# A change to a kernel

A Trainium2 kernel in raw Bass. Each change is traced through the code before it is run; then its result is given, and at the end why.

## The inputs

From the reference program:

~~~python
D_MODEL = 1024
BATCH = 1
SEQ = 256
DEPTH = 2
N_A = DEPTH // 2
N_B = DEPTH - N_A
D_FF = 2816
D_RNN = 1280
N_GATE_BLOCKS = 5
GATE_BW = D_RNN // N_GATE_BLOCKS
CONV_WIDTH = 4
LRU_C = 8.0
N_HEADS = 16
HEAD_DIM = D_MODEL // N_HEADS
DILATION_PAIRS = ((128, 1), (512, 4), (2048, 16))
N_GROUPS = len(DILATION_PAIRS)
DEEPNORM_ALPHA = float((2 * DEPTH) ** 0.25)
DEEPNORM_BETA = float((8 * DEPTH) ** -0.25)
LN_EPS = 1e-5
NEG_INF = -1e30
N_META = 16
CHUNK = 128
PAD = (-N_META) % CHUNK
RET_HEADS = 4
RET_DK = 48
RET_DV = 96
RET_QK = RET_HEADS * RET_DK
RET_W = RET_HEADS * RET_DV
POOL_WINDOWS = (2, 4, 8, 16)
POOL_GROUP = 64
POOL_W = len(POOL_WINDOWS) * POOL_GROUP
FOX_HEADS = 6
FOX_DH = 64
FOX_W = FOX_HEADS * FOX_DH
D_MIX = RET_W + POOL_W + FOX_W
IN_SPLITS = (RET_QK, RET_QK, RET_W, RET_W, POOL_W, FOX_W, FOX_W, FOX_W, FOX_HEADS)
D_IN = sum(IN_SPLITS)
D_FF_2 = -(-8 * D_MODEL // (3 * 256)) * 256
ROPE_BASE = 10000.0
NEG_INF_2 = -1e30
def setup_inputs(seed=0):
    out = dict(first_inputs(seed))
    for name, value in second_inputs(seed + 1).items():
        if name != "x":
            out[name + "_2"] = value
    return out
def setup_inputs(seed=0):
    import zlib
    import numpy as np
    out = dict(_drawn_inputs(seed))
    spreads = {}
    factors = {'rg_conv_b': 5.294,
     'rg_gate_b': 8.0,
     'ln_emb_g_2': 5.212,
     'ln_emb_b_2': 5.05,
     'ret_gn_g_2': 8.0,
     'ln1_g_2': 3.87,
     'ln1_b_2': 3.765,
     'ln2_g_2': 4.111,
     'ln2_b_2': 3.903}
    for name, (base, spread) in spreads.items():
        noise = np.random.default_rng([zlib.crc32(name.encode()), seed]).standard_normal(out[name].shape)
        drawn = base * np.exp(spread * noise) if base else spread * noise
        out[name] = __import__('jax').numpy.asarray(drawn.astype(out[name].dtype))
    for name, factor in factors.items():
        out[name] = (out[name] * factor).astype(out[name].dtype)
    return out
~~~

## The kernel

This version passes the check below. Parts that the changes do not touch are left out, as marked.

~~~python
import numpy as np
import concourse.bass as bass
from concourse import mybir
P = 128
D = 1024
KD = D // P
SEQ = 256
META = 16
TOK = SEQ + META
FF = 2816
KF = FF // P
HALF_F = KF // 2
# ... lines 13 to 31 left out
SLOTS = 4
AHEAD = 2
# ... lines 34 to 50 left out
N_PAR = C_BF + LAYERS_2
# ... lines 52 to 61 left out
class Stage:
    def __init__(self, name, chunks, tiles, units):
        self.name, self.chunks, self.tiles, self.units = name, chunks, tiles, units
        self.cols = tiles * P
        self.n0 = self.u0 = 0
def plan():
# ... lines 68 to 76 left out
    for st in s:
        st.n0, st.u0 = n, u
        n += st.chunks
        u += st.units
    for a, b in zip(s, s[1:]):
        a.next = b
    s[-1].next = None
    return s
def build(nc, x_in, meta_in, par_in, con_in, bias_in, con2_in, poolw_in, weights, out):
# ... lines 86 to 88 left out
    stages = plan()
    by_name = {st.name: st for st in stages}
# ... lines 91 to 114 left out
    con = place("con", [3 * P])
    ident, ones_d, ones_head = con[:, 0:P], con[:, P:2 * P], con[:, 2 * P:3 * P]
    par = place("par", [N_PAR])
    ab = place("ab", [N_LN * KD])
    eps = place("eps", [1])
# ... lines 120 to 124 left out
    spare = place("spare", [1])
# ... lines 126 to 167 left out
    w_a = place("w_a", [2, POOL_PAD + TOK])
    w_b = place("w_b", [2, POOL_PAD + TOK])
    std4 = place("std4", [TOK])
    cursor[0] = hhi_at + 10 * TOK * 4
    s_fox = place("s_fox", [2, FOX_SCORES])
    pT_fox = place("pT_fox", [2, KEYS_ALL])
    dg_fox = place("dg_fox", [2, 3, P])
    nmax_f = place("nmax_f", [2, 3])
    den_f = place("den_f", [2, 3])
    rden_f = place("rden_f", [2, 3])
    assert cursor[0] <= hlo_at
    cursor[0] = hlo_at + 10 * TOK * 4
    rot_in = place("rot_in", [4, TOK])
    rot = place("rot", [4, TOK])
    rtmp = place("rtmp", [2, TOK])
    sqh = place("sqh", [2, TOK])
    assert cursor[0] <= hlo_at + KF * TOK * 4
    psum = nc.psum_tensor("psum", [P, 8, 512], fp32)
    ps = psum.__enter__()
    sems = []
    def sem(name):
# ... lines 189 to 194 stand in the diff
    raw_landed = [sem(f"raw_landed{i}") for i in range(SLOTS)]
    w_hi_done = sem("w_hi_done")
    w_lo_done = sem("w_lo_done")
    chunk_used = sem("chunk_used")
    acc_free = sem("acc_free")
    x_hi_done = sem("x_hi_done")
    x_ready = sem("x_ready")
    ax_done = sem("ax_done")
    gate_done = sem("gate_done")
    h_hi_done = sem("h_hi_done")
    h_ready = sem("h_ready")
    mean_done = sem("mean_done")
    shift_done = sem("shift_done")
    shifted = sem("shifted")
    ax_shifted = sem("ax_shifted")
    xc_done = sem("xc_done")
    sums_done = sem("sums_done")
    stat_done = sem("stat_done")
    msq_done = sem("msq_done")
    sq_done = sem("sq_done")
    var_ready = sem("var_ready")
# ... lines 216 to 223 left out
    par_done = sem("par_done")
# ... lines 225 to 277 left out
    def steps(eng, count, body, start=0, done=0):
        full = (count - AHEAD) // SLOTS
        for s in range(SLOTS * done, SLOTS * start):
            body(s // SLOTS, s % SLOTS)
        if full - start > 1:
            with eng.Fori(start, full) as i:
                for j in range(SLOTS):
                    body(i, j)
        else:
            full = start
        for s in range(SLOTS * full, count):
            body(s // SLOTS, s % SLOTS)
    def at(st, i, j):
        return SLOTS * i + (st.n0 + j), (st.n0 + j) % SLOTS, i + (st.n0 + j) // SLOTS
    def ahead(st, i, j):
        cols = st.cols
        if isinstance(i, int) and SLOTS * i + j + AHEAD >= st.chunks:
            if st.next is None:
                return None
            cols = st.next.cols
        return *at(st, i, j + AHEAD), cols
    norms = [("out0", SEQ, "x"), ("rg_out", SEQ, "x"), ("out1", SEQ, "x"), ("out2", SEQ, "x"),
             ("o", SEQ, "x"), ("out3", SEQ, "y"), ("emb", TOK, "x"), ("mixo0", TOK, "x"),
             ("out4", TOK, "x"), ("mixo1", SEQ, "x"), ("out5", SEQ, "y")]
    norm_no = {name: n for n, (name, _, _) in enumerate(norms)}
    version, versions = {"start": 0}, 1
    for name, _, kind in norms:
        if kind == "x":
            version[name] = versions
            versions += 1
    tok0 = lambda T: TOK - T
    x_of = {}
    now = "start"
    for st in stages:
        x_of[st.name] = version[now]
        if st.name in norm_no:
            now = st.name if st.name in version else "emb"
    tokens = {st.name: SEQ if st.n0 < by_name["mix0"].n0 or st.n0 > by_name["mix1"].n0 else TOK for st in stages}
# ... lines 316 to 329 stand in the diff
                sp.wait_ge(w_lo_done, n - SLOTS + 1)
            sp.dma_start(raw[slot][:, 0:st.cols], weights[st.name][SLOTS * i + j]).then_inc(raw_landed[slot], 16)
        for st in stages:
            start = 0
# ... lines 334 to 339 stand in the diff
                sp.wait_ge(h_ready, KF + KR)
                sp.dma_start(dist[:, :], bias_in).then_inc(bias_landed, 16)
            if st.name == "out3":
                sp.wait_ge(at_ready, PAIRS)
                sp.dma_start(con2[:, :], con2_in).then_inc(con2_landed, 16)
                sp.dma_start(poolw[:, :, :, ], poolw_in).then_inc(con2_landed, 16)
            full = st.chunks // SLOTS
            if full - start > 1:
                with sp.Fori(start, full) as i:
                    for j in range(SLOTS):
                        load(st, i, j)
            else:
                full = start
            for s in range(SLOTS * full, st.chunks):
                load(st, s // SLOTS, s % SLOTS)
        for k in range(KD):
            sp.wait_ge(y_done, KD + k + 1)
            sp.dma_start(out[:, k, :], r[:, k, META:TOK]).then_inc(out_landed, 16)
        sp.wait_ge(out_landed, 16 * KD)
    @block.tensor
    def _(pe):
        def products(slot, tile, hi, lo, bank, T, start, stop):
            w = slice(tile * P, (tile + 1) * P)
# ... lines 363 to 375 left out
        def first_two(st):
            T = tokens[st.name]
            for j in range(2):
                pe.wait_ge(w_lo_done, st.n0 + j + 1)
            for k in range(KD):
                pe.wait_ge(x_ready, KD * x_of[st.name] + k + 1)
                for j in range(2):
                    last = products((st.n0 + j) % SLOTS, k, *x_tile(k, T), j, T, k == 0, k == KD - 1)
                    if k == KD - 1:
                        last.then_inc(chunk_used, 1)
        def all_from_x(st, behind):
            pe.wait_ge(acc_free, st.u0)
            first_two(st)
            for j in range(2, SLOTS):
                from_x(st, 0, j, j, behind(0, j))
            steps(pe, st.chunks, lambda i, j: from_x(st, i, j, j, behind(i, j)), start=1, done=1)
        def from_h(st, i, j, tiles, ready=None):
            T = tokens[st.name]
            t = slice(h_at(st), h_at(st) + T)
            n, slot, _ = at(st, i, j)
            pe.wait_ge(acc_free, SLOTS * i + (st.u0 + j - 3))
            pe.wait_ge(w_lo_done, n + 1)
            for k in range(tiles):
                if ready and j == 0 and isinstance(i, int) and i == 0:
                    ready(k)
                last = products(slot, k, h_hi[:, k, t], h_lo[:, k, t], j, T, k == 0, k == tiles - 1)
            last.then_inc(chunk_used, 1)
            shift(st, i, j)
# ... lines 404 to 409 stand in the diff
            st = by_name[f"in{f}"]
            all_from_x(st, lambda i, j: 2 * i + (st.u0 + j // 2 - 1))
            so = by_name[f"out{f}"]
            T = tokens[so.name]
            pe.wait_ge(acc_free, so.u0)
            def half(i, j):
                n, slot, _ = at(so, i, j)
                if j % 2 == 0:
                    pe.wait_ge(acc_free, 2 * i + (so.u0 + j // 2 - 1))
                pe.wait_ge(w_lo_done, n + 1)
                for t in range(HALF_F):
                    k = (j % 2) * HALF_F + t
                    if t == 0 or k >= KF - 2:
                        pe.wait_ge(h_ready, h_base[f] + (HALF_F if k == 0 else KF - 2 if t == 0 else k + 1))
                    last = products(slot, t, h_hi[:, k, 0:T], h_lo[:, k, 0:T], j // 2, T, k == 0, k == KF - 1)
                last.then_inc(chunk_used, 1)
                shift(so, i, j)
            steps(pe, so.chunks, half, start=1)
        def layer_norm(name):
            n = norm_no[name]
            T = norms[n][1]
            t = slice(tok0(T), TOK)
# ... lines 432 to 441 left out
            if name == "emb":
# ... lines 443 to 452 left out
            else:
# ... lines 454 to 457 left out
                pe.wait_ge(acc_free, by_name[name].u0 + by_name[name].units)
# ... lines 459 to 468 left out
        def recurrent():
            st = by_name["rg_u"]
            all_from_x(st, lambda i, j: SLOTS * i + (st.u0 + j - 3))
            sg = by_name["rg_gate"]
# ... lines 473 to 482 left out
            sy = by_name["rg_y"]
            pe.wait_ge(acc_free, sy.u0)
            steps(pe, sy.chunks, lambda i, j: from_x(sy, i, j, j, SLOTS * i + (sy.u0 + j - 3)))
            so = by_name["rg_out"]
            pe.wait_ge(acc_free, so.u0)
            steps(pe, so.chunks, lambda i, j: from_h(so, i, j, KR, ready=lambda k: pe.wait_ge(h_ready, KF + k + 1)))
        def keys_values():
            st = by_name["kv"]
# ... lines 491 to 497 left out
        def attention():
            st = by_name["q"]
# ... lines 500 to 506 left out
            def scores(a):
                hp, rows = a // 2, slice(HD * (a % 2), HD * (a % 2 + 1))
# ... lines 509 to 528 left out
            def values(a):
# ... lines 530 to 534 left out
                col = slice(HD * a, HD * (a + 1))
# ... lines 536 to 556 left out
            so = by_name["o"]
            steps(pe, so.chunks, lambda i, j: from_h(so, i, j, KD, ready=lambda k: pe.wait_ge(at_ready, k + 1)))
        def hybrid(l):
            st = by_name[f"mix{l}"]
# ... lines 561 to 568 left out
            def token_tiles(t):
                return slice(t * P, min((t + 1) * P, TOK))
            def fox_scores(h):
                rows = slice(HD * (h % 2), HD * (h % 2 + 1))
# ... lines 573 to 577 left out
                for q, (bank, c, n) in enumerate(((2, 0, P), (2, P, 2 * P), (3, 0, TOK))):
                    o = ps[0:P if q < 2 else META, bank, c:c + n]
                    nc.tensor.matmul(o, qf[rows, h // 2, token_tiles(q)], kf[rows, h // 2, 0:n], start=True, stop=False)
                    sel = con2[LOGIT_ROW:LOGIT_ROW + FOX_HEADS, B_SEL + h * P:B_SEL + h * P + (P if q < 2 else META)]
                    last = nc.tensor.matmul(o, sel, frow[LOGIT_ROW:LOGIT_ROW + FOX_HEADS, 1, 0:n], start=False, stop=True)
                last.then_inc(scored, 1)
            def fox_transposed(h):
# ... lines 585 to 587 left out
                for k in range(3):
                    for q in range(k, 3):
                        m = P if q < 2 else META
                        kn = P if k < 2 else META
# ... lines 592 to 595 left out
            def by_values(o, v, col, weights_t):
                for k in range(3):
                    kn = P if k < 2 else META
# ... lines 599 to 601 left out
            def fox_values(h):
# ... lines 603 to 607 left out
                by_values(o, vf_tok, slice(HD * h, HD * (h + 1)), pT_fox[:, h % 2, :]).then_inc(pv_done, 1)
            def transposes(src, tiles, dst_bank):
                for t in range(3):
                    for m in range(tiles):
                        last = nc.tensor.transpose(ps[0:P if t < 2 else META, dst_bank[t][0], dst_bank[t][1] + m * P:dst_bank[t][1] + (m + 1) * P],
# ... lines 613 to 634 left out
            def ret_scores(h):
                n = RET_HEADS * l + h
                rows = slice(32 * h, 32 * h + 32)
                if h >= 2:
                    pe.wait_ge(ret_d, n - 1)
                for k in range(3):
                    kn = P if k < 2 else META
                    o = ps[0:kn, 3 + h % 2, KEY_AT[k]:KEY_AT[k] + KEY_COLS[k]]
                    for half in range(2):
                        last = nc.tensor.matmul(o, rot[rows, 2 + half, token_tiles(k)], rot[rows, half, k * P:TOK],
                                                start=half == 0, stop=half == 1)
                last.then_inc(ret_s, 1)
            def ret_values(h):
# ... lines 648 to 651 left out
                by_values(acc(out_bank[h], 512), vr_tok, slice(P * h, P * (h + 1)), s_fox[:, h % 2, 0:KEYS_ALL]).then_inc(ret_o, 1)
# ... lines 653 to 659 left out
            pe.wait_ge(vt2_copied, 4 * l + 4)
            for m in range(2):
                last = nc.tensor.matmul(acc((2, 5)[m], TOK), poolw[:, l, m, :], w_b[:, m, POOL_PAD:], start=True, stop=True)
            last.then_inc(pool_mm, 1)
            for h in range(RET_HEADS):
                n = RET_HEADS * l + h
                pe.wait_ge(ret_osb, n + 1)
                nc.tensor.matmul(acc(out_bank[h], TOK), ones_head, osb[:, h, :], start=True, stop=True).then_inc(ret_mean, 1)
            for h in range(RET_HEADS):
                n = RET_HEADS * l + h
                pe.wait_ge(ret_sq, n + 1)
                last = nc.tensor.matmul(ps[0:RET_HEADS, 3, 0:TOK], con2[:, B_HEAD + RET_HEADS * h:B_HEAD + RET_HEADS * (h + 1)],
                                        sqh[:, h % 2, :], start=h == 0, stop=h == RET_HEADS - 1)
                last.then_inc(ret_var, 1)
            pe.wait_ge(ret_rstd, l + 1)
            for h in range(RET_HEADS):
                nc.tensor.matmul(acc(out_bank[h], TOK), con2[0:RET_HEADS, B_EXP + h * P:B_EXP + (h + 1) * P],
                                 std4[0:RET_HEADS, :], start=True, stop=True).then_inc(ret_bc, 1)
            so = by_name[f"mixo{l}"]
            def mixed(k):
                if k < RET_HEADS:
                    pe.wait_ge(ret_ready, RET_HEADS * l + k + 1)
# ... lines 682 to 688 stand in the diff
        layer_norm("rg_out")
        ffn(1)
        layer_norm("out1")
        keys_values()
        ffn(2)
        layer_norm("out2")
        attention()
        layer_norm("o")
        ffn(3)
        layer_norm("out3")
        layer_norm("emb")
        for l in range(LAYERS_2):
            hybrid(l)
            layer_norm(f"mixo{l}")
            ffn(4 + l)
            layer_norm(f"out{4 + l}")
    @block.scalar
    def _(act):
        own = [0]
        def link(ins):
            own[0] += 1
            ins.then_inc(act_step, 1)
            act.wait_ge(act_step, own[0])
        def round_chunk(n, slot, rnd, cols):
            act.wait_ge(raw_landed[slot], 16 * rnd + 16)
            if not isinstance(n, int) or n >= SLOTS:
# ... lines 715 to 734 stand in the diff
            def step(i, j):
                round_ahead(st, i, j)
                if j % 2 == 0:
                    p = 2 * i + j // 2
# ... lines 739 to 749 stand in the diff
            T = tokens[st.name]
            t = slice(tok0(T), TOK)
            if isinstance(i, int) and i + j == 0:
                return
            if isinstance(i, int) and i + j == 1:
                act.wait_ge(shifted, shifts_before(st) + 1)
                nc.scalar.activation(sq[:, 0, t], r[:, 0, t], ACT.Square).then_inc(sq_done, 1)
            act.wait_ge(acc_free, i + (st.u0 + j + 1))
            nc.scalar.activation(sq[:, i + j, t], r[:, i + j, t], ACT.Square).then_inc(sq_done, 1)
# ... lines 759 to 764 stand in the diff
            n = norm_no[name]
# ... lines 766 to 776 stand in the diff
                if kind == "x":
                    nc.scalar.activation(x_hi[:, k, t], r[:, k, t], ACT.Identity, bias=b(k)).then_inc(x_hi_done, 1)
                else:
                    nc.scalar.activation(r[:, k, t], r[:, k, t], ACT.Identity, bias=b(k)).then_inc(y_done, 1)
            if name == "out3":
                for k in range(KD):
                    act.wait_ge(shifted, n + 1 + k + 1)
                    nc.scalar.activation(sq[:, k, :], r[:, k, :], ACT.Square).then_inc(sq_done, 1)
            if kind == "x":
                for k in range(KD):
                    nc.scalar.activation(ax[:, k, t], r[:, k, t], ACT.Identity, scale=ALPHA,
                                         bias=ab[:, KD * n + k:KD * n + k + 1]).then_inc(ax_done, 1)
        def recurrent():
            st = by_name["rg_u"]
            col = lambda c, k: par[:, c + k:c + k + 1]
            for s in range(KR):
                round_ahead(st, s // SLOTS, s % SLOTS)
                act.wait_ge(chunk_used, st.n0 + s + 1)
                if s == 0:
                    act.wait_ge(pad_zero, 1)
                if s >= 2:
                    act.wait_ge(conv_done, s - 1)
# ... lines 799 to 802 left out
            sg = by_name["rg_gate"]
            act.wait_ge(spc_done, 1)
            for b in range(GATE_BLOCKS):
                round_ahead(sg, b // SLOTS, b % SLOTS)
                act.wait_ge(chunk_used, sg.n0 + b + 1)
# ... lines 808 to 819 left out
            sy = by_name["rg_y"]
            for s in range(KR):
# ... lines 822 to 824 left out
                act.wait_ge(chunk_used, sy.n0 + s + 1)
# ... lines 826 to 828 left out
            for half in range(2):
                c = slice(5 * half, 5 * half + 5)
                act.wait_ge(v_arg, 5 * half + 5)
                nc.scalar.activation(tnh[:, c, :], tnh[:, c, :], ACT.Sqrt).then_inc(v_root, 1)
            act.wait_ge(acc_free, sy.u0 + KR)
            for half in range(2):
                c = slice(5 * half, 5 * half + 5)
                nc.scalar.activation(ybr[:, c, :], ybr[:, c, :], ACT.Gelu_apprx_tanh).then_inc(gelu_done, 1)
            squares(by_name["rg_out"])
        def keys_values():
            st = by_name["kv"]
            for s in range(2 * KD):
                round_ahead(st, s // SLOTS, s % SLOTS)
                act.wait_ge(chunk_used, st.n0 + s + 1)
# ... lines 843 to 845 left out
            for t in range(2):
                for half in range(2):
                    nc.scalar.activation(v_tok[:, t, 512 * half:512 * half + 512], ps[:, 4 + 2 * t + half, :],
                                         ACT.Copy).then_inc(v_copied, 1)
        def attention():
            st = by_name["q"]
            def query(s):
                round_ahead(st, s // SLOTS, s % SLOTS)
                act.wait_ge(chunk_used, st.n0 + s + 1)
# ... lines 855 to 892 left out
            squares(by_name["o"])
        def hybrid(l):
            st = by_name[f"mix{l}"]
            f0 = FOX_HEADS * l
            lr = slice(LOGIT_ROW, LOGIT_ROW + FOX_HEADS)
            def tile(s):
                round_ahead(st, s // SLOTS, s % SLOTS)
                act.wait_ge(chunk_used, st.n0 + s + 1)
                src = acc(s % 2, TOK)
                if s == 0:
                    bf = par[lr, C_BF + l:C_BF + l + 1]
# ... lines 904 to 924 left out
            def exps(h):
                act.wait_ge(nmax_done, HEADS + f0 + h + 1)
                b = h % 2
                for q, (c, n) in enumerate(((0, P), (P, 2 * P), (3 * P, TOK))):
                    m = P if q < 2 else META
# ... lines 930 to 932 left out
            def copy_transposed(h):
# ... lines 934 to 938 left out
                nc.scalar.activation(pT_fox[0:META, h % 2, KEY_AT[2]:], ps[0:META, 4, KEY_AT[2]:KEYS_ALL], ACT.Copy).then_inc(pT_copied, 1)
# ... lines 940 to 942 left out
            def copy_values(n, dst, banks, cols):
                act.wait_ge(vt2_done, 2 * l + n + 1)
                for t in range(2):
                    ins = nc.scalar.activation(dst[:, t, 0:cols], ps[:, banks[t], 0:cols], ACT.Copy)
                    if t:
                        ins.then_inc(vt2_copied, 1)
                nc.scalar.activation(dst[0:META, 2, 0:cols], ps[0:META, banks[2], 0:cols], ACT.Copy).then_inc(vt2_copied, 1)
# ... lines 950 to 958 left out
                copy_transposed(h)
            tile(WIN_TILES - 1)
            round_output(2)
            copy_values(1, vr_tok, (6, 7, 2), RET_HEADS * P)
            act.wait_ge(acc_free, st.u0 + st.units)
            nc.scalar.activation(gsb[:, :, :], gsb[:, :, :], ACT.Silu).then_inc(silu2, 1)
            out_bank = (0, 1, 6, 7)
            for h in range(RET_HEADS):
                act.wait_ge(ret_o, RET_HEADS * l + h + 1)
                nc.scalar.activation(osb[:, h, :], acc(out_bank[h], TOK), ACT.Copy).then_inc(ret_osb, 1)
            act.wait_ge(pool_mm, l + 1)
            for m in range(2):
                nc.scalar.activation(h_hi[:, RET_HEADS + m, :], acc((2, 5)[m], TOK), ACT.Copy,
                                     scale=par[:, C_PS + 2 * l + m:C_PS + 2 * l + m + 1]).then_inc(pool_hi, 1)
            for h in range(RET_HEADS):
                n = RET_HEADS * l + h
                act.wait_ge(ret_xc, n + 1)
                if h >= 2:
                    act.wait_ge(ret_var, n - 1)
                nc.scalar.activation(sqh[:, h % 2, :], osb[:, h, :], ACT.Square).then_inc(ret_sq, 1)
            act.wait_ge(ret_var, RET_HEADS * (l + 1))
            nc.scalar.activation(std4[0:RET_HEADS, :], ps[0:RET_HEADS, 3, 0:TOK], ACT.Sqrt,
# ... lines 981 to 987 stand in the diff
        layer_norm("rg_out")
        ffn(1)
        layer_norm("out1")
        keys_values()
        ffn(2)
        layer_norm("out2")
        attention()
        layer_norm("o")
        ffn(3)
        layer_norm("out3")
        layer_norm("emb")
        for l in range(LAYERS_2):
            hybrid(l)
            layer_norm(f"mixo{l}")
            ffn(4 + l)
            layer_norm(f"out{4 + l}")
    @block.vector
    def _(dve):
        own = [0]
        def link(ins):
            own[0] += 1
            ins.then_inc(dve_step, 1)
            dve.wait_ge(dve_step, own[0])
        V = nc.vector
        f = lambda ap: ap.bitcast(fp32)
        def rest_of_chunk(n, slot, rnd, cols):
            dve.wait_ge(w_hi_done, n + 1)
# ... lines 1015 to 1020 stand in the diff
        def log1p(e, s, s2, p):
            link(V.tensor_scalar(s, e, 2.0, None, ALU.add))
            link(V.reciprocal(s, s))
            link(V.tensor_tensor(s, s, e, ALU.mult))
            link(V.tensor_tensor(s2, s, s, ALU.mult))
            link(V.tensor_scalar(p, s2, 1.0 / 17, None, ALU.mult))
            for odd in (15, 13, 11, 9, 7, 5, 3):
                link(V.scalar_tensor_tensor(p, p, 1.0 / odd, s2, ALU.add, ALU.mult))
# ... lines 1029 to 1040 stand in the diff
            link(V.scalar_tensor_tensor(s, p, 1.0, s, ALU.add, ALU.mult))
            link(V.tensor_scalar(s2, par[:, C_LAM:C_LAM + KR], -1.0, 0.0, ALU.mult, ALU.max))
            link(V.scalar_tensor_tensor(s, s, 2.0, s2, ALU.mult, ALU.add))
            link(V.tensor_scalar(nspc[:, :], s, -8.0, None, ALU.mult))
            V.tensor_scalar(spc[:, :], s, 8.0, None, ALU.mult).then_inc(spc_done, 1)
            dve.sem_inc(par_done, 1)
        def ffn(fn):
            st = by_name[f"in{fn}"]
            T = tokens[st.name]
            h0 = h_base[fn]
            def step(i, j):
                rest_ahead(st, i, j)
                if j % 2:
                    b = j // 2
                    p = 2 * i + b
                    dve.wait_ge(chunk_used, SLOTS * i + (st.n0 + j + 1))
                    dve.wait_ge(gate_done, 2 * i + (KF * fn + b + 1))
                    V.tensor_tensor(prod[:, b, 0:T], sgate[:, b, 0:T], acc(j, T), ALU.mult).then_inc(acc_free, 1)
                    dve.wait_ge(acc_free, 2 * i + (st.u0 + b + 1))
                    V.tensor_copy(h_hi[:, p, 0:T], prod[:, b, 0:T]).then_inc(h_hi_done, 1)
# ... lines 1061 to 1067 stand in the diff
                rest_ahead(so, i, j)
                if j % 2:
                    add_tile(so, 2 * i, j // 2, j // 2, SLOTS * i + (so.n0 + j + 1), 0.5 if fn < 4 else 1.0)
            steps(dve, so.chunks, out_step, start=1)
        def new_sums(st):
            dve.wait_ge(ax_done, KD * (x_of[st.name] + 1))
            link(V.memset(sums[:, :, :], 0.0))
        def add_tile(st, i, j, bank, chunks_used, scale):
            T = tokens[st.name]
            t = slice(tok0(T), TOK)
            m = i + j
            first = isinstance(i, int) and m == 0
            last = isinstance(i, int) and m == KD - 1
            def less_shift(tile, signal):
                return V.scalar_tensor_tensor(tile, acc(7, T), float(-KD), tile, ALU.mult, ALU.add).then_inc(signal, 1)
            def add_square(late):
                dve.wait_ge(sq_done, i + (KD * norm_no[st.name] + j - late + 1))
                return V.tensor_tensor(sums[:, 1, t], sums[:, 1, t], sq[:, i + (j - late), t], ALU.add)
            if isinstance(i, int) and m == 1:
                dve.wait_ge(shift_done, norm_no[st.name] + 1)
                less_shift(r[:, 0, t], shifted)
                dve.wait_ge(shifted, shifts_before(st) + 1)
                V.tensor_tensor(sums[:, 0, t], sums[:, 0, t], r[:, 0, t], ALU.add)
            if not first:
                less_shift(ax[:, m, t], ax_shifted)
                dve.wait_ge(ax_shifted, i + ((KD - 1) * n_sums[st.name] + j))
            if last:
                link(add_square(2))
# ... lines 1096 to 1101 stand in the diff
                dve.wait_ge(acc_free, i + (st.u0 + j + 1))
                V.tensor_tensor(sums[:, 0, t], sums[:, 0, t], r[:, m, t], ALU.add)
        def add_to_ax(st):
            new_sums(st)
            def step(i, j):
                rest_ahead(st, i, j)
                add_tile(st, SLOTS * i, j, j, SLOTS * i + (st.n0 + j + 1), 1.0)
            steps(dve, st.chunks, step)
        def layer_norm(name):
            n = norm_no[name]
            _, T, kind = norms[n]
            t = slice(tok0(T), TOK)
            nt = len(token_starts(T))
            def centre(k):
                if name == "emb":
                    dve.wait_ge(sq_done, KD * n + k + 2)
                mean = acc(4, T).unsqueeze(1).broadcast_to([P, 2, T])
                V.tensor_tensor(r[:, k:k + 2, t], r[:, k:k + 2, t], mean, ALU.subtract).then_inc(xc_done, 1)
            if name == "emb":
                dve.wait_ge(shift_done, n + 1)
                for k in range(KD):
                    dve.wait_ge(y_done, k + 1)
# ... lines 1124 to 1135 left out
            for k in range(KD + 1):
# ... lines 1137 to 1140 left out
                if k < KD:
                    V.scalar_tensor_tensor(r[:, k, t], r[:, k, t], par[:, C_G + KD * n + k:C_G + KD * n + k + 1],
                                           acc(6, T), ALU.mult, ALU.mult).then_inc(xn_done, 1)
                if k and kind == "x":
                    c = C_B + KD * n + k - 1
                    dve.wait_ge(x_hi_done, KD * v + k)
                    V.scalar_tensor_tensor(x_lo[:, k - 1, t], r[:, k - 1, t], par[:, c:c + 1], f(x_hi[:, k - 1, t]),
                                           ALU.add, ALU.subtract).then_inc(x_ready, 1)
        def recurrent():
            st = by_name["rg_u"]
            V.memset(upad[:, :, 0:CONV - 1], 0.0).then_inc(pad_zero, 1)
            for s in range(KR):
                rest_ahead(st, s // SLOTS, s % SLOTS)
                dve.wait_ge(u_raw, s + 1)
                dve.wait_ge(acc_free, st.u0 + s + 1)
                for j in range(CONV - 1):
                    ins = V.scalar_tensor_tensor(uc[:, s, :], upad[:, s % 2, j:j + SEQ],
                                                 par[:, C_CW + j * KR + s:C_CW + j * KR + s + 1], uc[:, s, :], ALU.mult, ALU.add)
# ... lines 1159 to 1166 left out
            sg = by_name["rg_gate"]
            for b in range(GATE_BLOCKS):
                rest_ahead(sg, b // SLOTS, b % SLOTS)
                dve.wait_ge(acc_free, sg.u0 + b + 1)
                c = slice(2 * b, 2 * b + 2)
                V.tensor_tensor(uc[:, c, :], uc[:, c, :], ybr[:, c, :], ALU.mult).then_inc(iu_done, 1)
            sy = by_name["rg_y"]
            for s in range(KR):
                rest_ahead(sy, s // SLOTS, s % SLOTS)
                dve.wait_ge(dec_done, s + 1)
                link(V.tensor_tensor(a2[:, s % 2, :], dec[:, s, :], dec[:, s, :], ALU.mult))
                V.scalar_tensor_tensor(tnh[:, s, :], a2[:, s % 2, :], 1.0, tnh[:, s, :], ALU.add, ALU.mult).then_inc(v_arg, 1)
            for half in range(2):
                c = slice(5 * half, 5 * half + 5)
                dve.wait_ge(v_root, half + 1)
                link(V.tensor_tensor(uc[:, c, :], uc[:, c, :], tnh[:, c, :], ALU.mult))
                for s in range(5 * half, 5 * half + 5):
                    V.tensor_tensor_scan(tnh[:, s, :], dec[:, s, :], uc[:, s, :], 0.0, ALU.mult, ALU.add).then_inc(dve_step, 1)
                    own[0] += 1
                dve.wait_ge(dve_step, own[0])
                dve.wait_ge(gelu_done, half + 1)
                link(V.tensor_tensor(dec[:, c, :], tnh[:, c, :], ybr[:, c, :], ALU.mult))
                for s in range(5 * half, 5 * half + 5):
                    V.tensor_copy(h_hi[:, s, 0:SEQ], dec[:, s, :]).then_inc(h_hi_done, 1)
                for s in range(5 * half, 5 * half + 5):
                    dve.wait_ge(h_hi_done, KF + s + 1)
                    V.tensor_tensor(h_lo[:, s, 0:SEQ], dec[:, s, :], f(h_hi[:, s, 0:SEQ]), ALU.subtract).then_inc(h_ready, 1)
# ... lines 1194 to 1200 stand in the diff
                rest_ahead(st, s // SLOTS, s % SLOTS)
            def bias_max(a):
                slope = float(2.0 ** (-8.0 * (a + 1) / HEADS))
                b = a % 2
                dve.wait_ge(scored, a + 1)
                if a >= 2:
                    dve.wait_ge(pT_done, a - 1)
                for bank, c, n in ((2, 0, GROUPS * P), (3, GROUPS * P, 2 * SEQ), (4, GROUPS * P + 2 * SEQ, SEQ)):
                    ins = V.scalar_tensor_tensor(s_at[:, b, c:c + n], dist[:, c:c + n], slope, ps[:, bank, 0:n],
                                                 ALU.mult, ALU.add)
                ins.then_inc(biased, 1)
                dve.wait_ge(biased, a + 1)
                V.tensor_reduce(nmax[:, b, 0:1], s_at[:, b, 0:GROUPS * P], AX.X, ALU.max, negate=True)
                V.tensor_reduce(nmax[:, b, 1:2], s_at[:, b, GROUPS * P:], AX.X, ALU.max, negate=True).then_inc(nmax_done, 1)
            def diagonals(a):
                b = a % 2
                dve.wait_ge(probs, a + 1)
                link(V.reciprocal(rden[:, b, :], den[:, b, :]))
                for q in range(2):
                    ins = V.tensor_scalar(dg[:, b, q, :], ident, rden[:, b, q:q + 1], None, ALU.mult)
                ins.then_inc(dg_done, 1)
# ... lines 1222 to 1243 left out
            add_to_ax(by_name["o"])
        def hybrid(l):
            st = by_name[f"mix{l}"]
            f0 = FOX_HEADS * l
            lr = slice(LOGIT_ROW, LOGIT_ROW + FOX_HEADS)
            k2 = lambda c, n: con2[:, c:c + n]
            def rest(s):
                rest_ahead(st, s // SLOTS, s % SLOTS)
# ... lines 1252 to 1259 left out
            def mask_max(h):
# ... lines 1261 to 1266 left out
                V.tensor_tensor(s_fox[0:META, b, 3 * P:], ps[0:META, 3, 0:TOK],
                                con2[0:META, B_MASK + 3 * P:B_MASK + FOX_SCORES], ALU.add).then_inc(biased, 1)
# ... lines 1269 to 1271 left out
                V.tensor_reduce(nmax_f[0:META, b, 2:3], s_fox[0:META, b, 3 * P:], AX.X, ALU.max, negate=True).then_inc(nmax_done, 1)
            def diagonals(h):
# ... lines 1274 to 1276 left out
                link(V.reciprocal(rden_f[0:META, b, 2:3], den_f[0:META, b, 2:3]))
                for q in range(3):
                    m = P if q < 2 else META
                    ins = V.tensor_scalar(dg_fox[0:m, b, q, 0:m], con[0:m, 0:m], rden_f[0:m, b, q:q + 1], None, ALU.mult)
# ... lines 1281 to 1285 left out
            def rotate(which):
# ... lines 1287 to 1289 left out
                for half, (p, q, op) in enumerate(((cos, sin, ALU.subtract), (sin, cos, ALU.add))):
                    V.tensor_tensor(rtmp[:, 0, :], x1, p, ALU.mult)
                    link(V.tensor_tensor(rtmp[:, 1, :], x2, q, ALU.mult))
                    ins = V.tensor_tensor(rot[:, 2 * which + half, :], rtmp[:, 0, :], rtmp[:, 1, :], op)
                    ins.then_inc(rot_done, 1)
                    dve.wait_ge(rot_done, 4 * l + 2 * which + half + 1)
            def pool():
# ... lines 1297 to 1299 left out
                both = slice(0, 2)
# ... lines 1301 to 1304 left out
                tok = slice(POOL_PAD, end)
                half = P // 2
                for m in range(2):
                    V.tensor_copy(w_b[0:half, m, tok], w_a[0:half, m, tok]).then_inc(dve_step, 1)
# ... lines 1309 to 1329 left out
            def decay(h):
# ... lines 1331 to 1336 left out
                V.tensor_tensor(s_fox[0:META, h % 2, KEY_AT[2]:KEYS_ALL], ps[0:META, 3 + h % 2, KEY_AT[2]:KEYS_ALL],
                                con2[0:META, c + KEY_AT[2]:c + KEYS_ALL], ALU.mult).then_inc(ret_d, 1)
# ... lines 1339 to 1345 left out
            for m in range(2):
                dve.wait_ge(pool_hi, 2 * l + m + 1)
                V.scalar_tensor_tensor(h_lo[:, RET_HEADS + m, :], acc((2, 5)[m], TOK),
                                       par[:, C_PS + 2 * l + m:C_PS + 2 * l + m + 1], f(h_hi[:, RET_HEADS + m, :]),
# ... lines 1350 to 1353 left out
            for h in range(RET_HEADS):
# ... lines 1355 to 1357 left out
                link(V.scalar_tensor_tensor(osb[:, h, :], osb[:, h, :], par[:, c:c + 1], acc(out_bank[h], TOK), ALU.mult, ALU.mult))
# ... lines 1359 to 1362 left out
            add_to_ax(by_name[f"mixo{l}"])
# ... lines 1364 to 1376 left out
        layer_norm("out3")
        layer_norm("emb")
# ... lines 1379 to 1388 left out
def constants():
    con = np.zeros((P, 3, P), np.float32)
    con[:, 0] = np.eye(P)
    con[:, 1] = 1.0 / D
    con[:RET_DV, 2] = 1.0 / RET_DV
# ... lines 1394 to 1425 left out
    c2[:META, B_MASK + 5 * P:B_MASK + 5 * P + META] = below[:META, :META]
    for n, w in enumerate(POOL_WINDOWS):
        rows = slice(64 * (n % 2), 64 * (n % 2) + 64)
        c2[rows, B_CNT + (n // 2) * TOK:B_CNT + (n // 2 + 1) * TOK] = 1.0 / np.minimum(np.arange(TOK) + 1, w)
    return con.reshape(P, 3 * P), bias, c2
def chunks(w, halves=1):
# ... lines 1432 to 1459 left out
def kernel(**inputs):
# ... lines 1461 to 1468 left out
    for f in range(6):
        weights[f"in{f}"] = chunks(ffn_in[f])
        weights[f"out{f}"] = chunks(ffn_out[f], 2)
    y_cols, u_cols = np.split(a["rg_w_in"][0], 2, axis=1)
    weights["rg_u"], weights["rg_y"] = chunks(u_cols), chunks(y_cols)
    gate = a["rg_gate_w"][0].reshape(2, GATE_BLOCKS, 2, P, 2, P)
    weights["rg_gate"] = np.ascontiguousarray(gate.transpose(1, 3, 0, 4, 2, 5).reshape(GATE_BLOCKS, P, 8 * P))
    weights["rg_out"] = chunks(a["rg_w_out"][0])
    weights["kv"] = chunks(a["kv_w"])
    q = a["attn_w_q"][0].reshape(D, GROUPS, PAIRS, P).transpose(0, 2, 1, 3)
    weights["q"] = chunks(q.reshape(D, GROUPS * PAIRS * P))
    weights["o"] = chunks(a["attn_w_o"][0])
    for l in range(LAYERS_2):
        weights[f"mix{l}"] = chunks(hybrid_columns(a["w_in_2"][l]))
        weights[f"mixo{l}"] = chunks(hybrid_rows(a["w_out_2"][l]))
# ... lines 1484 to 1488 left out
    par = np.zeros((P, N_PAR), f32)
    par[:, C_G:C_B] = tiles(np.concatenate(gains))
    par[:, C_B:C_CW] = tiles(np.concatenate(shifts))
    par[:, C_CW:C_CB] = tiles(a["rg_conv_w"][0].reshape(-1))
    par[:, C_CB:C_GB] = tiles(a["rg_conv_b"][0])
    par[:, C_GB:C_LAM] = tiles(a["rg_gate_b"][0].reshape(-1))
    par[:, C_LAM:C_GN] = tiles(a["rg_lam"][0])
    par[:RET_DV, C_GN:C_PS] = a["ret_gn_g_2"].reshape(-1, RET_DV).T
    par[:, C_PS:C_BF] = tiles(a["pool_scale_2"].reshape(-1))
    par[LOGIT_ROW:LOGIT_ROW + FOX_HEADS, C_BF:] = a["b_f_2"].T
    poolw = np.zeros((P, LAYERS_2, 2, P), f32)
    for l in range(LAYERS_2):
        for n in range(len(POOL_WINDOWS)):
            s = slice(64 * (n % 2), 64 * (n % 2) + 64)
            poolw[s, l, n // 2, s] = a["pool_w_2"][l, n]
    con, bias, con2 = constants()
    feature_major = lambda v: np.ascontiguousarray(v.reshape(-1, KD, P).transpose(2, 1, 0))
    arrays = {"x": feature_major(a["x"][0]), "meta": feature_major(a["meta_2"]), "par": par, "con": con,
# ... lines 1507 to 1511 left out
    build(nc, d["x"], d["meta"], d["par"], d["con"], d["bias"], d["con2"], d["poolw"],
# ... lines 1513 to 1515 left out
~~~

## The check

Each version is built for the chip and then run in the instruction-level simulator with its race detector on. The run must end, and the outputs must be finite and agree with the reference within bounds. A version can fail by a data race, a semaphore race, a deadlock, NaN or inf, wrong values, a read of memory that it has not written, or a refusal by the build. The simulator fills memory that was never written with NaN and refuses most reads of bytes that still belong to an earlier tile.

## Change 1, to the kernel above

~~~diff
--- before.py
+++ after.py
@@ -189,6 +189,7 @@
         s = nc.semaphore(name)
         sems.append(s)
         return s.__enter__()
+    x_landed = [sem(f"x_landed{i}") for i in range(2)]
     inputs_in = sem("inputs_in")
     bias_landed = sem("bias_landed")
     con2_landed = sem("con2_landed")
@@ -316,14 +317,12 @@
     h_at = lambda st: META if st.name == "mixo1" else 0
     token_starts = lambda T: [tok0(T) + min(t * P, T - P) for t in range(-(-T // P))]
     n_sums = {name: n for n, name in enumerate(x[0] for x in norms if x[0] != "emb")}
+    behind_norm = {a.next.name for a in stages if a.name in norm_no and a.next}
     shifts_before = lambda st: norm_no[st.name] + (KD - 1 if norm_no[st.name] > norm_no["emb"] else 0)
     acc = lambda bank, T: ps[:, bank, 0:T]
     h_base = [0, KF + KR, 2 * KF + KR, 3 * KF + KR, 4 * KF + KR, 5 * KF + KR]
     @block.sync
     def _(sp):
-        sp.dma_start(r[:, :, META:TOK], x_in).then_inc(inputs_in, 16)
-        sp.dma_start(par[:, :], par_in).then_inc(inputs_in, 16)
-        sp.dma_start(con[:, :], con_in).then_inc(inputs_in, 16)
         def load(st, i, j, first=False):
             n, slot, _ = at(st, i, j)
             if not first:
@@ -334,6 +333,11 @@
             if st.n0 == 0:
                 for j in range(SLOTS):
                     load(st, 0, j, first=True)
+                    if j < 2:
+                        half = slice(KD // 2 * j, KD // 2 * (j + 1))
+                        sp.dma_start(r[:, half, META:TOK], x_in[:, half, :]).then_inc(x_landed[j], 16)
+                sp.dma_start(par[:, :], par_in).then_inc(inputs_in, 16)
+                sp.dma_start(con[:, :], con_in).then_inc(inputs_in, 16)
                 sp.dma_start(r[:, :, 0:META], meta_in).then_inc(inputs_in, 16)
                 start = 1
             if st.name == "in1":
@@ -404,6 +408,7 @@
         def shift(st, i, j):
             if isinstance(i, int) and i == 0 and j == (2 if st.chunks == 2 * KD else 1):
                 T = tokens[st.name]
+                pe.wait_ge(inputs_in, 48)
                 pe.wait_ge(acc_free, st.u0 + 1)
                 nc.tensor.matmul(acc(7, T), ones_d, r[:, 0, tok0(T):TOK], start=True, stop=True).then_inc(shift_done, 1)
         def ffn(f):
@@ -682,7 +687,6 @@
                 elif k == RET_HEADS:
                     pe.wait_ge(pool_ready, 2 * l + 2)
             steps(pe, so.chunks, lambda i, j: from_h(so, i, j, MIX_K, ready=mixed))
-        pe.wait_ge(inputs_in, 64)
         ffn(0)
         layer_norm("out0")
         recurrent()
@@ -715,20 +719,30 @@
                 act.wait_ge(chunk_used, n - SLOTS + 1)
             nc.scalar.activation(whi[slot][:, 0:cols], raw[slot][:, 0:cols], ACT.Copy).then_inc(w_hi_done, 1)
         def round_ahead(st, i, j):
+            if st.name in behind_norm and isinstance(i, int) and i == 0 and j < 2:
+                return
             a = ahead(st, i, j)
             if a:
                 round_chunk(*a)
+        def before_norm(st):
+            nc.scalar.activation(spare[:, :], eps[:, :], ACT.Sqrt)
+            if st.next:
+                round_chunk(*ahead(st.next, 0, 0))
         def start():
-            act.wait_ge(inputs_in, 64)
-            for n in range(AHEAD):
-                round_chunk(n, n, 0, stages[0].cols)
+            round_chunk(0, 0, 0, stages[0].cols)
             for k in range(KD):
+                act.wait_ge(x_landed[k // (KD // 2)], 16)
                 nc.scalar.activation(x_hi[:, k, META:TOK], r[:, k, META:TOK], ACT.Copy).then_inc(x_hi_done, 1)
+                if k == 1:
+                    round_chunk(1, 1, 0, stages[0].cols)
+        def parameters():
             for k in range(KD):
                 nc.scalar.activation(ax[:, k, META:TOK], r[:, k, META:TOK], ACT.Copy, scale=ALPHA).then_inc(ax_done, 1)
+            act.wait_ge(inputs_in, 48)
             nc.scalar.activation(ab[:, :], par[:, C_B:C_B + N_LN * KD], ACT.Copy, scale=ALPHA).then_inc(par_done, 1)
             link(nc.scalar.activation(lser[:, 0, :], par[:, C_LAM:C_LAM + KR], ACT.Abs))
             nc.scalar.activation(lser[:, 1, :], lser[:, 0, :], ACT.Exp, scale=-1.0).then_inc(ser_e, 1)
+            act.wait_ge(par_done, 2)
         def ffn(f):
             st = by_name[f"in{f}"]
             T = tokens[st.name]
@@ -739,11 +753,15 @@
                     act.wait_ge(chunk_used, SLOTS * i + (st.n0 + j + 1))
                     act.wait_ge(acc_free, 2 * i + (st.u0 + j // 2 - 1))
                     nc.scalar.activation(sgate[:, j // 2, 0:T], acc(j, T), ACT.Silu).then_inc(gate_done, 1)
-            steps(act, st.chunks, step, start=int(st.n0 == 0))
+            steps(act, st.chunks, step, start=1)
+            if f == 0:
+                parameters()
             so = by_name[f"out{f}"]
             def out_step(i, j):
                 round_ahead(so, i, j)
                 if j % 2:
+                    if isinstance(i, int) and SLOTS * i + j == so.chunks - 1:
+                        before_norm(so)
                     square(so, 2 * i, j // 2)
             steps(act, so.chunks, out_step, start=1)
         def square(st, i, j):
@@ -759,6 +777,8 @@
         def squares(st):
             def step(i, j):
                 round_ahead(st, i, j)
+                if SLOTS * i + j == st.chunks - 1:
+                    before_norm(st)
                 square(st, SLOTS * i, j)
             steps(act, st.chunks, step)
         def layer_norm(name):
@@ -766,11 +786,13 @@
             _, T, kind = norms[n]
             t = slice(tok0(T), TOK)
             nt = len(token_starts(T))
-            nc.scalar.activation(spare[:, :], eps[:, :], ACT.Sqrt)
             act.wait_ge(stat_done, n + 1)
             nc.scalar.activation(msq[:, 0:nt], ps[:, 5, 0:nt], ACT.Square).then_inc(msq_done, 1)
             act.wait_ge(var_ready, n + 1)
             nc.scalar.activation(std_t[:, 0:nt], var_t[:, 0:nt], ACT.Sqrt, bias=eps[:, 0:1]).then_inc(std_done, 1)
+            nxt = None if name == "out3" else by_name["out3" if name == "emb" else name].next
+            if nxt:
+                round_chunk(*ahead(nxt, 0, 1))
             b = lambda k: par[:, C_B + KD * n + k:C_B + KD * n + k + 1]
             for k in range(KD):
                 act.wait_ge(xn_done, KD * n + k + 1)
@@ -981,7 +1003,6 @@
                                  bias=eps[0:RET_HEADS, 0:1]).then_inc(ret_std, 1)
             squares(by_name[f"mixo{l}"])
         start()
-        act.wait_ge(par_done, 2)
         ffn(0)
         layer_norm("out0")
         recurrent()
@@ -1015,6 +1036,8 @@
             V.tensor_tensor(wlo[slot][:, 0:cols], raw[slot][:, 0:cols], f(whi[slot][:, 0:cols]),
                             ALU.subtract).then_inc(w_lo_done, 1)
         def rest_ahead(st, i, j):
+            if st.name in behind_norm and isinstance(i, int) and i + j == 0:
+                return
             a = ahead(st, i, j)
             if a:
                 rest_of_chunk(*a)
@@ -1029,12 +1052,14 @@
         def start():
             link(V.memset(eps[:, :], LN_EPS))
             dve.sem_inc(acc_free, SLOTS)
-            for n in range(AHEAD):
-                rest_of_chunk(n, n, 0, stages[0].cols)
+            rest_of_chunk(0, 0, 0, stages[0].cols)
             for k in range(KD):
                 dve.wait_ge(x_hi_done, k + 1)
                 V.tensor_tensor(x_lo[:, k, META:TOK], r[:, k, META:TOK], f(x_hi[:, k, META:TOK]),
                                 ALU.subtract).then_inc(x_ready, 1)
+                if k == 1:
+                    rest_of_chunk(1, 1, 0, stages[0].cols)
+        def parameters():
             dve.wait_ge(ser_e, 1)
             s, s2, p = lser[:, 2, :], lser[:, 3, :], lser[:, 4, :]
             log1p(lser[:, 1, :], s, s2, p)
@@ -1061,7 +1086,9 @@
                     dve.wait_ge(h_hi_done, 2 * i + (h0 + b + 1))
                     V.tensor_tensor(h_lo[:, p, 0:T], prod[:, b, 0:T], f(h_hi[:, p, 0:T]),
                                     ALU.subtract).then_inc(h_ready, 1)
-            steps(dve, st.chunks, step)
+            steps(dve, st.chunks, step, start=1)
+            if fn == 0:
+                parameters()
             so = by_name[f"out{fn}"]
             new_sums(so)
             def out_step(i, j):
@@ -1096,6 +1123,8 @@
                 add_square(1).then_inc(sums_done, 1)
             elif not first and not (isinstance(i, int) and m == 1):
                 add_square(2)
+            if last and st.next:
+                rest_of_chunk(*ahead(st.next, 0, 0))
             dve.wait_ge(chunk_used, chunks_used)
             V.scalar_tensor_tensor(r[:, m, t], acc(bank, T), scale, ax[:, m, t], ALU.mult, ALU.add).then_inc(acc_free, 1)
             if not first and not last:
@@ -1194,7 +1223,7 @@
             add_to_ax(by_name["rg_out"])
         def keys_values():
             st = by_name["kv"]
-            steps(dve, st.chunks, lambda i, j: rest_ahead(st, i, j))
+            steps(dve, st.chunks, lambda i, j: rest_ahead(st, i, j), start=1)
         def attention():
             st = by_name["q"]
             def rest(s):
~~~

### Trace

1. The hunks, in order.
- New semaphores `x_landed[0..1]`; new set `behind_norm`, the stages that follow a norm stage.
- SP: x goes in two halves on `x_landed`; `par`, `con` and meta stay on `inputs_in`, total 48 instead of 64.
- PE: the wait for 64 is removed; `shift` waits `inputs_in` 48.
- ACT: `round_ahead` skips j=0,1 behind a norm; `before_norm` holds the dummy Sqrt on `eps` and `ahead(st.next,0,0)`; `layer_norm` rounds `ahead(nxt,0,1)`; `start` is split from `parameters`; the `par_done` wait moves; ffn uses `start=1`.
- DVE: `rest_ahead` skips j=0 behind a norm; the last `add_tile` does it instead; `start` is split from `parameters`; `start=1` in ffn and `keys_values`.

2. Chunk order on ACT. `ahead(st,i,j)` names chunk n0+4i+j+2. For a norm stage `so` with C chunks and next stage N (N.n0 = so.n0+C): step C-2 rounds N.n0, step C-1 rounds N.n0+1, `before_norm` rounds N.n0+2, `layer_norm` rounds N.n0+3, N skips j=0,1 and at j=2 rounds N.n0+4. Each chunk comes once and in order, so the `w_hi_done` counts are unchanged.

3. out3 and emb. `before_norm(out3)` rounds mix0's chunk 2; `layer_norm("out3")` has `nxt = None`; `layer_norm("emb")` rounds mix0's chunk 3. mix0 is in `behind_norm` as out3's next. For out5, `next` is None and both calls are skipped. The order holds.

4. Chunk order on DVE. Step C-1 calls `rest_ahead` (N.n0+1), then the last `add_tile` does N.n0+2. N skips j=0 and at j=1 does N.n0+3. Order is kept, and `w_lo_done` counts agree.

5. Are the skips reached with an integer i? `in{f}` now has `start=1` on ACT and DVE, so i=0 is unrolled. PE's `all_from_x` unrolls it already. kv on DVE gets `start=1`; ACT's kv, rg_u and `hybrid` use Python `s // SLOTS`. Is the last step an integer? With C=16, full = 14//4 = 3, and s=12..15 form the unrolled tail. With C=8, full = 1, so `full - start > 1` is false and all steps are unrolled; the unguarded comparison in `squares` is then on integers. Stage sizes in `plan` are left out; C=16 and C=8 follow from `half` and KD.

6. A cycle at the norm boundary? For C=16, `before_norm` rounds n = so.n0+18 and waits `chunk_used` ≥ n-3 = so.n0+15, chunk 14 consumed. PE's chunk 14 waits `acc_free` ≥ 6+u0+0, from tile 5 at step 11, and `w_lo_done`. Chunk 15 needs `w_lo_done` ≥ so.n0+16, given at step 13. Nothing there waits on ACT's step 15. The load of n waits `w_lo_done` ≥ so.n0+15, met.
DVE's last `add_tile` (m=7): `add_square(2)` needs square 5 and `add_square(1)` needs `sq_done` ≥ KD·n+7, square 6. Square 6 is issued at ACT step 13, before `before_norm`. For C=8 it is issued at step 6, after `acc_free` ≥ u0+7 from DVE's step 6. DVE's wait for `w_hi_done` of N.n0+2 is therefore satisfiable, and ACT's `square` 7 then waits for DVE's later `acc_free`. No cycle.

7. `layer_norm` rounds N.n0+3: it needs `chunk_used` ≥ N.n0, all of `so` consumed, and a load gated by `w_lo_done` ≥ N.n0. Both are met. SP-side gates: at in1 SP waits `h_ready` ≥ KF+KR before loading in1's chunks; that was needed already for in1's chunk 0 during rg_out and is reached before rg_out. The same holds for `at_ready` at out3. The slot overwritten, `whi[(N.n0+3)%4]`, belongs to so's last chunk and is released by that `chunk_used` wait.

8. Start-up. SP issues load 0, x half 0, load 1, x half 1, loads 2 and 3, then `par`, `con`, meta. Each x half has its own semaphore with one DMA, waited at 16. `inputs_in` is waited only at the full 48. The Trainium skill, "DMA: Bandwidth & Descriptors", says only the complete count means that all data landed; the full count is what both waits use. ACT reads `r[:,k]` after `x_landed[k//4]`; DVE reads it after `x_hi_done` ≥ k+1. ACT rounds chunk 1 after k=1 and DVE follows in the same order. PE's `first_two` waits `w_lo_done` 1, 2, then `x_ready`. No cycle.

9. `parameters` on ACT, now after in0. The `ax` writes read `r`, covered by the earlier `x_landed` waits. `par` is read after `inputs_in` 48. DVE's `parameters` waits `ser_e` ≥ 1, which follows that wait, so its `par` reads are ordered. ACT waits `par_done` ≥ 2: one increment from `ab`, one from DVE. DVE reaches `parameters` after its in0 steps, which need ACT's rounds up to out0's chunk 1 and all gates, all issued earlier. No cycle. `new_sums` waits `ax_done` ≥ 8, met.

10. `dve.sem_inc(par_done, 1)` is a sequencer increment behind `spc`. What does ACT's wait protect? `eps` is written by a linked memset at DVE's start, so it is complete before that increment; `before_norm(out0)` reads `eps` after the wait for 2. `spc` has its own `spc_done`. `ab` is read in `layer_norm` after the same wait, which needs the engine-attached increment of `ab`. These reads are closed.

11. Does `lser` share bytes with live data? It was written at start, before any ffn work; it is now written after in0, while `h_hi`, `h_lo`, `prod` and `sgate` are in use. The kernel overlays regions through `cursor`. The placement of `lser` is left out, so this stays open.

12. PE without the wait for 64. `ones_d` is first read in `shift`, behind `inputs_in` 48. Is `shift` called during in0? `from_x` is left out; in `half` it fires at i=0, j=2, unrolled by `start=1`. Later `ident` and `ones_d` reads follow in PE order. `r[:,0]` is guarded by `acc_free` ≥ u0+1. The meta columns are read in "emb", far behind waits chained from ACT's and PE's 48.

13. DVE reads of `con` and `par` come after `ser_e`. DVE's write of `r[:,m]` in `add_tile` follows `ax_done` ≥ 8, so ACT's reads of `r` are complete, and `x_landed` is inherited through `x_hi_done`.

14. The dummy Sqrt. It writes `spare` once per norm, except emb, which loses only the table preload. Consecutive writes to `spare` have waits between them on later ACT increments, such as `msq_done` returning through `var_ready`. It moves between `Square` instructions; the Trainium skill, "ScalarE: Activation LUTs", says the compiler places a table load before each activation that needs one.

15. ACT neighbours: `round_chunk` N.n0+1 and N.n0+2 write different `whi` slots. In `layer_norm` it stands between `std_t` and waits on `xn_done`, with no shared bytes. Mid-values of `w_hi_done` come from one engine, so each wait has one meaning.

16. Weighing. Chunk order, semaphore counts and the start-up waits close on printed lines. The riskiest new access is DVE's `rest_of_chunk(*ahead(st.next,0,0))` in the last `add_tile`, closed by `dve.wait_ge(w_hi_done, n + 1)` and by square 6 preceding `before_norm`. The placement of `lser` is the unprinted risk. The forecast is a pass.

Verdict before the run: it passes the check (chance of passing: 77 in 100).

### Result

The version passed the check.

## Why change 1 passed

A near version failed with a data race:

~~~text
RaceCondition: Single-core race (core 0)
READ(raw3_52) without proper synchronization with prior op WRITE(raw3_52) that updates raw_landed3 to 640, but this READ only waited on raw_landed3 >= 624. The prior op is SDMA packets on HWDGE queue of SP (qSPDynamicHW) engines 0,1,2,3,4,5,6,7,8,9,10,11,12,13,14,15 (#165 on engine 0).
Prior Instruction I-517 :  SP DMACopy out=[dt.float32@raw3_52_set:[[1408, 128], [1, 1024]], R64[SP_bcreg0_lo:SP_bcreg0_hi]] in=[dt.float32@w_kv_set:R[SP_tmp_515][[1024, 128], [1, 1024]], R64[SP_bcreg0_lo:SP_bcreg0_hi]] queue=qSPDynamicHW mode=Copy oob_is_err=True cce_op=AluOpType.bypass single_packet=False ant_dge_precooked=True  update:S[raw_landed3]+=16
[cut]
~~~

From that version to this one:

~~~diff
--- before.py
+++ after.py
@@ -1224,5 +1224,5 @@
         def keys_values():
             st = by_name["kv"]
-            steps(dve, st.chunks, lambda i, j: rest_ahead(st, i, j))
+            steps(dve, st.chunks, lambda i, j: rest_ahead(st, i, j), start=1)
         def attention():
             st = by_name["q"]
~~~

The change moves each post-norm stage's chunk 2 on the vector engine into the last `add_tile`, and `rest_ahead` drops the old call only when `isinstance(i, int) and i + j == 0`. The deciding rule is in the code: `steps` passes an integer i only outside `Fori`. For kv, 16 chunks give full = 14//4 = 3; with start=0, `full - start > 1` puts i=0 inside `Fori`, the skip does not fire, and chunk 2 is processed twice. `start=1` in `keys_values` unrolls s=0..3.

The message fits. The read waited for `raw_landed3` ≥ 624 = 16·38+16, chunk 4·38+3 = 155; I-517 raises it to 640, chunk 159, from `w_kv`. Sizes inferred from the printed loops (44+16+10+5+10+8+44+16 = 153, `plan` left out) make 155 kv's chunk 2 and 159 its chunk 6. The first `rest_of_chunk` of 155 brings `w_lo_done` to 156, which releases `sp.wait_ge(w_lo_done, n - SLOTS + 1)` for 159. The repeated read of `raw[3]` is then unordered with that DMA. The message is cut before it names the reader, but among the printed reads of `raw` no other fits: ACT's read of 155 precedes that increment through `w_hi_done`, and its read of 159 waits for 640. The extra increment would also release later loads one chunk early (not run). In this version the vector engine reads each chunk once, after ACT's read, so that wait covers the slot's last read. The pass is a simulator result only.

On a chip. No chip run of this version is shown, and a pass in the simulator leaves that open.

The trace in hindsight. Step 5 decided it: it asked whether each skip sees an integer i and noted `start=1` for kv, though without following the duplicate read; step 4's "counts agree" depends on it. Step 16 ranked the moved `rest_of_chunk` riskiest; the near run shows the danger was repeating it, not its `w_hi_done` wait. Steps 5 and 6 inferred stage sizes from left-out `plan`; step 12 rested on left-out `from_x`, step 14 on the left-out `var_ready` increment, step 3 on partly omitted `hybrid` lines. The pass settles step 11's `lser` doubt for the simulator run only.

To carry over. When work is moved out of a loop's first trip by a guard such as `isinstance(i, int)`, check for every caller, on every engine, that the first trip is really unrolled. A repeated trip rereads a ring slot already released and shifts the counting semaphore.
